# Two-layer multi-mixer transformer with split-precision weight matmuls

A Trainium2 kernel in raw Bass, and a series of changes to it. Each change is traced through the code, then its result is given.

Weights arrive slab by slab: the sync queue loads each slab into `raw`, the scalar engine copies it into `whi`, and the vector engine subtracts to get the remainder `wlo`. For every slab the tensor engine accumulates three products, high times high, high times low and low times high, in columns `0:T` of one of four PSUM banks. The vector engine evacuates the bank and raises `evac`, and the tensor engine waits for the `evac` of the slab four earlier before it reuses a bank. The semaphores `raw0` to `raw3`, `slab_done`, `hi_ready` and `lo_ready` order the rest of that pipeline, while attention, convolution and normalisation work is interleaved as generators such as `beside` and `taps`. Dependent vector instructions are ordered by `link` in unrolled code and by `link_in_loop` in loops, where `loops_end` keeps the running total of `dve_loop_order`.

## The inputs

The reference program's inputs, by name, type and shape:

~~~text
x: float32 [1, 256, 2048]
p: float32 [2, 1, 256, 256]
positions: int32 [1, 256]
g_mix: float32 [2, 2048]
w_in: float32 [2, 2048, 4928]
g_qa: float32 [2, 512]
g_kva: float32 [2, 256]
w_q_up: float32 [2, 512, 768]
w_kv_up: float32 [2, 256, 1024]
g_qn: float32 [2, 192]
g_kn: float32 [2, 192]
w_sc: float32 [2, 3, 512]
w_cf: float32 [2, 31, 512]
b_cf: float32 [2, 512]
g_cf_ln: float32 [2, 512]
b_cf_ln: float32 [2, 512]
g_ret: float32 [2, 4, 128]
w_o: float32 [2, 2048, 2048]
g_ffn: float32 [2, 2048]
w_up: float32 [2, 2048, 11264]
w_ffn_conv: float32 [2, 3, 11264]
w_down: float32 [2, 5632, 2048]
g_pe: float32 [2, 2048]
w_pe: float32 [2, 256, 2048]
w_pg: float32 [2, 2048, 2048]
norm_g_2: float32 [2, 2048]
w_in_2: float32 [2, 2048, 7700]
fox_fb_2: float32 [2, 4]
diff_lam_2: float32 [2, 4, 64]
diff_norm_g_2: float32 [2, 128]
gla_wa2_2: float32 [2, 16, 256]
gla_ba_2: float32 [2, 256]
gla_norm_g_2: float32 [2, 128]
w_out_2: float32 [2, 2048, 2048]
final_norm_g_2: float32 [2048]
~~~

## The kernel

This version passes the check below. Parts that the changes do not touch are left out, as marked.

~~~python
from contextlib import ExitStack
import numpy as np
import concourse.bass as bass
from concourse import mybir
F32 = mybir.dt.float32
F32R = mybir.dt.float32r
I32 = mybir.dt.int32
ALU = mybir.AluOpType
ACT = mybir.ActivationFunctionType
AX = mybir.AxisListType.X
P = 128
T = 256
D = 2048
DC = D // P
L = 2
F = 5632
FC = F // P
NG = 4
GC = FC // NG
HEADS = 4
DVE_CF, POOL_CF = (0, 1), (2, 3)
EPS = 1e-6
RAW = 4
PI = float(np.pi)
LEVELS = (128, 64, 32, 16, 8, 4, 2, 1)
FINE = (16, 8, 4, 2, 1, 0)
A_ZQ, A_ZKV, A_ZKR, A_SCB, A_SCC, A_SCH, A_CFA, A_CFG, A_RQ, A_RK, A_RV, A_RG = (
    0, 512, 768, 832, 1344, 1856, 2368, 2880, 3392, 3648, 3904, 4416)
B_FQ, B_FF, B_FG, B_DQ, B_MQ, B_GQ, B_GA, B_GG = 0, 1536, 1540, 2052, 4100, 6148, 7172, 7188
def rotation(half, group):
    m = np.zeros((P, P), np.float32)
    for base in range(0, P, group):
        for i in range(half):
            m[base + half + i, base + i] = -1.0
            m[base + i, base + half + i] = 1.0
    return m
def rope_rows(rot, group):
    inv = (np.float32(500000.0) ** (-np.arange(0, rot, 2, dtype=np.float32) / np.float32(rot))).astype(np.float32)
    ang = (np.arange(T, dtype=np.float32)[:, None] * inv[None, :]).astype(np.float32)
    cos, sin = np.ones((P, T), np.float32), np.zeros((P, T), np.float32)
    for base in range(0, P, group):
        for i in range(rot):
            cos[base + i] = np.cos(ang[:, i % (rot // 2)].astype(np.float64))
            sin[base + i] = np.sin(ang[:, i % (rot // 2)].astype(np.float64))
    return cos, sin
# ... lines 46 to 69 left out
CONST = constant_blocks()
CONST_AT, CONST_W = {}, 0
# ... lines 72 to 74 left out
TABLES = np.concatenate(rope_rows(16, 64) + rope_rows(32, 128), 1)
for _k, _n in enumerate(("cos_diff", "sin_diff", "cos_moba", "sin_moba")):
    CONST_AT[_n] = (CONST_AT["decay0"][0] + _k * T, T)
VECTORS = (("g_mix", 16), ("g_qa", 4), ("g_kva", 2), ("g_qn", 2), ("g_kn", 2), ("w_sc", 12), ("w_cf", 124),
# ... lines 79 to 81 left out
class Run:
    def __init__(self, name, w, kt, m, count, col, src, k0=0, loop=False):
        self.name, self.w, self.kt, self.m, self.count, self.col = name, w, kt, m, count, col
        self.src, self.k0, self.loop, self.first = src, k0, loop, 0
def build(nc, d, out):
    with ExitStack() as ctx:
        _build(nc, d, out, ctx)
    return nc
def _build(nc, d, out, ctx):
    def sb(name, shape, dt=F32):
        return ctx.enter_context(nc.sbuf_tensor(name, shape, dt))
    x = sb("x", [P, DC, T])
    H = sb("H", [P, DC, 2 * T], F32R)
# ... lines 95 to 121 left out
    area = nc.sbuf_tensor("z", [P, 32, T], F32)
    z = area.__enter__()
    area_y = nc.sbuf_tensor("y", [P, DC, T], F32)
    y = area_y.__enter__()
    area_y.__exit__(None, None, None)
    area_cq = nc.sbuf_tensor("cq", [P, 6, 2 * T], F32R)
# ... lines 128 to 130 left out
    G = ctx.enter_context(nc.sbuf_tensor("G", [P, 2, GC, 2 * T], F32R))
    ctx.enter_context(nc.sbuf_tensor("rest_of_y", [P, 48 * T - 2 * GC * 2 * T], F32))
    bank = [ctx.enter_context(nc.psum_tensor(f"bank{b}", [P, 512], F32)) for b in range(4)]
    pS = ctx.enter_context(nc.psum_tensor("pS", [P, 512], F32))
    pT = ctx.enter_context(nc.psum_tensor("pT", [P, 512], F32))
    pO = ctx.enter_context(nc.psum_tensor("pO", [P, 512], F32))
    pX = ctx.enter_context(nc.psum_tensor("pX", [P, 512], F32))
    aux = [pS, pT, pO, pX]
    sems = {}
    def S(name):
        if name not in sems:
            sems[name] = ctx.enter_context(nc.semaphore(name))
        return sems[name]
    def C(name, a=0, b=None):
        at, w = CONST_AT[name]
        return cst[:, at + a:at + (w if b is None else b)]
# ... lines 147 to 153 left out
    def col(name, l, k=0):
        at = col_at[name, l] + k
        return cols[:, at:at + 1]
# ... lines 157 to 175 left out
    def straight(c0, step=P):
        return lambda i, j: c0 + (i * 4 + j) * step
    runs, by = [], {}
    def add(key, *a, **k):
        r = Run(key, *a, **k)
        r.first = sum(q.count for q in runs)
        runs.append(r)
        by[key] = r
# ... lines 184 to 215 left out
    def run_of(n):
        for r in runs:
            if r.first <= n < r.first + r.count:
                return r
        return None
    def groups(eng, r, tail):
        full = (r.count - tail) // 4 if r.loop else 0
        if full >= 2:
            with eng.Fori(0, full) as i:
                for j in range(4):
                    yield i, j
        else:
            full = 0
        for k in range(4 * full, r.count):
            yield k // 4, k % 4
    def at_run(r, i, j, ahead=0):
        return run_of(r.first + 4 * i + j + ahead) if isinstance(i, int) else r
    Y_ORDER = [[12, 13, 14, 15, 4, 5, 6, 7, 0, 1, 2, 3, 8, 9, 10, 11],
               [12, 13, 14, 15, 0, 1, 2, 3, 4, 5, 6, 7, 8, 9, 10, 11]]
    def zd(k):
        return z[:, (28 + k) % 32, :]
    def decay_at(v):
        return small2[:] if v % 2 == 0 else tmp[:, 2, :]
    def advance(beside, stages=2):
        for _ in range(stages if beside is not None else 0):
            next(beside, None)
    def finish(beside):
        for _ in beside:
            pass
    block = ctx.enter_context(nc.Block())
    @block.sync
    def _(sp):
        xs = d["x"][0].rearrange("(b t) f -> t b f", t=P)
        sp.dma_start(z[:, 0:16, :].rearrange("p (b c) t -> p b (c t)", b=2), xs).then_inc(S("x_in"), 16)
        for r in runs:
            for i, j in groups(sp, r, 0):
# ... lines 252 to 256 left out
                sp.dma_start(raw[:, slot, 0:r.kt * r.m].rearrange("p (k m) -> p k m", m=r.m),
                             src).then_inc(S(f"raw{slot}"), 16)
        sp.wait_ge(S("out_stored"), 16 * 8)
    @block.gpsimd
    def _(pool):
# ... lines 262 to 267 left out
        def square_sum(final):
# ... lines 269 to 273 left out
            if done["tap"]:
                pool.wait_ge(S("cf_pool"), done["tap"])
            for c in range(DC):
                pool.wait_ge(*final(c))
# ... lines 278 to 290 left out
        def slab_of(key):
            return lambda c: (S("evac"), by[key].first + c + 1)
        def activations(l, g):
            r = by["up", l, g]
            base = (l * NG + g) * GC
            pool.wait_ge(S("square_sum"), done["norm"])
            for i, j in groups(pool, r, 2):
                if j % 2 == 0:
                    continue
                pair = 2 * i + j // 2
                pool.wait_ge(S("evac"), r.first + 4 * i + j + 1)
                pool.wait_ge(S("gate_silu"), 1 + base + pair + 1)
                pool.wait_ge(S("g_ready"), 1 + base + pair)
                pool.tensor_tensor(act_f[:], tmp[:, 3, :], tmp[:, 2, :], ALU.mult).then_inc(S("act_f32"), 1)
                pool.wait_ge(S("g_hi"), base + pair + 1)
                gg = G[:, g % 2, bass.ds(pair, 1), :].rearrange("p a t -> p (a t)")
                pool.tensor_tensor(gg[:, T:2 * T], act_f[:], gg[:, 0:T].bitcast(F32),
                                   ALU.subtract).then_inc(S("g_ready"), 1)
        square_sum(lambda c: (S("x_chunk"), c // 2 + 1))
        for l in range(L):
            pool.wait_ge(S("head_out"), 8 * l + HEADS)
            pool.wait_ge(S("square_sum"), done["norm"])
            for c in POOL_CF:
                pool.wait_ge(S("evac"), by["cfa", l].first + c + 1)
                u, o = z[:, 28 + c, :], z[:, 16 + c, :]
                for s in range(31):
                    if done["tap"]:
                        pool.wait_ge(S("cf_pool"), done["tap"])
                    done["tap"] += 1
                    w = col("w_cf", l, (30 - s) * 4 + c).to_broadcast([P, T - s])
                    pool.tensor_tensor(sqtmp[:, s:T], u[:, 0:T - s], w, ALU.mult).then_inc(S("cf_product"), 1)
                    pool.wait_ge(S("cf_product"), done["tap"])
                    before = o[:, s:T] if s else col("b_cf", l, c).to_broadcast([P, T])
                    pool.tensor_tensor(o[:, s:T], before, sqtmp[:, s:T], ALU.add).then_inc(S("cf_pool"), 1)
# ... lines 325 to 333 left out
                for v in range(len(LEVELS)):
                    pool.wait_ge(S("level_exp"), len(LEVELS) * pair + v + 1)
                    if pair or v > 1:
                        pool.wait_ge(S("level_done"), 9 * pair + max(v - 1, 0))
                    if pair and v == 0:
                        pool.wait_ge(S("gla_fine"), 2 * pair)
                    e = decay_at(v)
                    pool.tensor_tensor(w4[:, 2 * (v % 2), :], z[:, 2 + c, :], e, ALU.mult)
                    pool.tensor_tensor(w4[:, 2 * (v % 2) + 1, :], z[:, c, :], e, ALU.mult).then_inc(S("level_ready"), 1)
            square_sum(slab_of(("wout", l)))
    @block.tensor
    def _(pe):
        cnt = {}
        def nth(name):
            cnt[name] = cnt.get(name, 0) + 1
            return cnt[name]
        def run(key, operand=None, beside=None):
            r = by[key]
            for i, j in groups(pe, r, 0):
                n = r.first + j
                pe.wait_ge(S("lo_ready"), n + 4 * i + 1)
                if not (isinstance(i, int) and n + 4 * i < 4):
                    pe.wait_ge(S("evac"), n + 4 * i - 3)
                b = bank[n % 4]
                for k in range(r.kt):
                    if k == r.kt * 6 // 8:
                        advance(beside, 1)
                    if operand is not None and (isinstance(i, int) and i == 0 and j == 0 or r.loop and j == 0):
                        operand(k)
                    w = slice(k * r.m, (k + 1) * r.m)
                    o = b[0:r.m, 0:T]
                    pe.matmul(o, whi[:, n % 2, w], r.src[:, k, 0:T], start=k == 0, stop=False)
                    pe.matmul(o, whi[:, n % 2, w], r.src[:, k, T:2 * T], start=False, stop=False)
                    last = pe.matmul(o, wlo[:, n % 2, w], r.src[:, k, 0:T], start=False, stop=k == r.kt - 1)
                last.then_inc(S("slab_done"), 1)
                advance(beside, 1)
        def transposed(pieces):
            for rnd in range(0, len(pieces), 4):
                k = nth("setup_round")
                if k > 4:
                    pe.wait_ge(S("x_chunk"), k - 4)
                for q, piece in enumerate(pieces[rnd:rnd + 4]):
                    last = pe.transpose(aux[(k - 1) % 4][:, q * P:(q + 1) * P], piece, C("ident"))
                last.then_inc(S("setup_turn"), 1)
        def norm_sum():
            k = nth("norm")
            pe.wait_ge(S("square_sum"), k)
            pe.matmul(pX[:, 0:T], ones[:], sqacc[:], start=True, stop=True).then_inc(S("norm_sum"), 1)
        def norm_beside():
            yield
            norm_sum()
            yield
        def h_ready(base):
            return lambda c: pe.wait_ge(S("h_ready"), base + c + 1)
        def y_ready(base, block_):
            return lambda c: pe.wait_ge(S("h_ready"), base + Y_ORDER[block_].index(c) + 1)
        def sum_features(src, chunks, dst, wait, rows_=P):
            pe.wait_ge(*wait)
            for c in range(chunks):
                last = pe.matmul(dst, ones[0:rows_, :], src(c), start=c == 0, stop=c == chunks - 1)
            last.then_inc(S("feature_sum"), 1)
        def token_sums(srcs):
            for s, parts in enumerate(srcs):
                for t in range(2):
                    for m, (src, n) in enumerate(parts):
                        last = pe.matmul(pX[:, 2 * s + t:2 * s + t + 1], src[0:n, t * P:(t + 1) * P], ones[0:n, 0:1],
                                         start=m == 0, stop=m == len(parts) - 1, skip_group_check=True)
            last.then_inc(S("feature_sum"), 1)
        def spread(n):
            pe.wait_ge(S("inverted"), nth("spread"))
            for c in range(n):
                last = pe.matmul(pX[:, c * P:(c + 1) * P], inv_rms[:, c:c + 1].to_broadcast([P, P]), C("ident"),
                                 start=True, stop=True, skip_group_check=True)
            last.then_inc(S("spread"), 1)
        def head_sum():
            pe.wait_ge(S("head_sq"), nth("head_sq"))
            token_sums([[(small2, P)]])
        def scores(pairs, wait):
            k = nth("scores")
            pe.wait_ge(*wait)
            if k > 1:
                pe.wait_ge(S("masked"), k - 1)
            for a, b, q0, w in ((0, P, 0, P), (P, 3 * P, P, T)):
                for m, (q, kk) in enumerate(pairs):
                    last = pe.matmul(pS[:, a:b], q[:, q0:q0 + P], kk[:, 0:w], start=m == 0, stop=m == len(pairs) - 1)
            last.then_inc(S("scores"), 1)
        def turn_probs(unit):
            k = nth("turn")
            pe.wait_ge(S("probs"), k)
            for b in range(3):
                last = pe.transpose(pT[:, b * P:(b + 1) * P], soft[:, unit, b * P:(b + 1) * P], C("ident"))
            last.then_inc(S("probs_turned"), 1)
        def turn_v(v):
            k = nth("turn_v")
            if k > 1:
                pe.wait_ge(S("head_out"), k - 1)
            for b in range(2):
                last = pe.transpose(pO[:, T + b * P:T + (b + 1) * P], v[:, b * P:(b + 1) * P], C("ident"))
            last.then_inc(S("v_turned"), 1)
        def prob_v():
            k = nth("pv")
            pe.wait_ge(S("probT"), k)
            pe.wait_ge(S("vtok"), k)
            pe.matmul(pO[:, 0:T], vtok[:, 0:P], probT[:, 0:T], start=True, stop=False)
            pe.matmul(pO[:, P:T], vtok[:, P:T], probT[:, T:384], start=False, stop=True).then_inc(S("head_pv"), 1)
        def rotate(mats, wait):
            pe.wait_ge(*wait)
            for o, (lhs, src) in enumerate(mats):
                last = pe.matmul(pX[0:lhs.shape[1], o * T:(o + 1) * T], lhs, src, start=o == 0, stop=True,
                                 skip_group_check=True)
            last.then_inc(S("rotated"), 1)
        def free_rotate(lhs, src):
            k = nth("rope")
            if k > 1:
                pe.wait_ge(S("rope_done"), k - 1)
            pe.matmul(pX[:, 0:T], lhs, src, start=True, stop=True).then_inc(S("rotated"), 1)
        def heads(qkv, fox=None):
            def first(h):
                q, kk, _ = qkv[h]
                if fox is None:
                    scores([(q, kk)], (S("rope_done"), cnt["ropes"]))
                else:
                    fox_scores(h, q, kk, fox)
# ... lines 457 to 478 left out
        def ret_heads(l):
            yield
            yield
            pe.wait_ge(S("evac"), by["ret", l].first + 4)
            for h in range(2):
                for s in range(2):
# ... lines 485 to 514 left out
            def sums():
                pe.wait_ge(S("mla_sq"), nth("mla"))
                token_sums([[(w4[:, 2 * m, :], P), (w4[:, 2 * m + 1, :], 64)] for m in range(2)])
# ... lines 518 to 539 left out
        def ropes(lhs, key, chunk):
            pe.wait_ge(S("head_out"), cnt["pv"])
            for c in range(8):
                pe.wait_ge(S("evac"), by[key].first + c + 1)
                free_rotate(lhs, z[:, (chunk + c) % 32, :])
                yield
            cnt["ropes"] = cnt["rope"]
        def gla_heads(l):
            yield
            yield
            for c in range(2):
                pe.wait_ge(S("evac"), by["glaa", l].first + 1)
                pe.wait_ge(S("tables_in"), 32)
                last = pe.matmul(pX[:, c * T:(c + 1) * T], wa2[:, l, c * P:(c + 1) * P], small[0:16, :],
# ... lines 554 to 596 left out
        def fox_heads(l):
            yield
            yield
            yield
            yield
            yield from heads([(z[:, 12 + h, :], z[:, 16 + h, :], z[:, 20 + h, :]) for h in range(HEADS)], l)
            yield from ropes(C("rot_diff"), ("diff", l), 28)
# ... lines 604 to 606 left out
            def first(h, s):
                q, kk = zd(h)[64 * s:64 * s + 64], zd(4 + h)[64 * s:64 * s + 64]
                scores([(q, kk)], (S("rope_done"), cnt["ropes"]))
# ... lines 610 to 702 left out
    def _(act):
        cnt = {}
        def nth(name):
            cnt[name] = cnt.get(name, 0) + 1
            return cnt[name]
        def link(ins):
            k = nth("link")
            ins.then_inc(S("act_order"), 1)
            act.wait_ge(S("act_order"), k)
        def split_hi(r, i, j, ahead):
            rr = at_run(r, i, j, ahead)
            if rr is None:
                return
            n = r.first + j + ahead
            w = rr.kt * rr.m
            act.wait_ge(S(f"raw{n % RAW}"), 16 * (n // RAW + 1 + i))
            act.activation(whi[:, n % 2, 0:w], raw[:, n % RAW, 0:w], ACT.Copy).then_inc(S("hi_ready"), 1)
        def run(key, beside=None):
            r = by[key]
            for i, j in groups(act, r, 2):
                act.wait_ge(S("slab_done"), r.first + j + 4 * i + 1)
                split_hi(r, i, j, 2)
                yield i, j
                advance(beside)
        def root(dst, src, mean):
            act.activation(dst, src, ACT.Sqrt, scale=mean, bias=eps[:]).then_inc(S("root"), 1)
        def norm():
            act.wait_ge(S("norm_sum"), nth("norm"))
            act.activation(rms[:], pX[:, 0:T], ACT.Sqrt, scale=1.0 / D, bias=eps[:]).then_inc(S("rms"), 1)
        def h_hi(src, name, base):
            for c in range(DC):
                if name:
                    act.wait_ge(S(name), base + c + 1)
                act.activation(H[:, c, 0:T], src(c), ACT.Copy).then_inc(S("h_hi"), 1)
        def y_hi(block_, lo, hi):
            for c in Y_ORDER[block_][lo:hi]:
                act.activation(H[:, c, 0:T], y[:, c, :], ACT.Copy).then_inc(S("h_hi"), 1)
        def norm_h():
            k = nth("norm_h")
            norm()
            h_hi(lambda c: tmp[:, c % 4, :], "h_f32", DC * (k - 1))
        def x_hi(g, l, name, base):
            for c in range(DC):
                act.wait_ge(S(name), base + (c // 2 + 1 if name == "x_chunk" else c + 1))
                act.activation(H[:, c, 0:T], x[:, c, :], ACT.Copy, scale=col(g, l, c)).then_inc(S("h_hi"), 1)
        def exp_rows(unit):
            k = nth("exp")
            act.wait_ge(S("row_max"), k)
            for b, (lo, hi) in enumerate(((0, P), (P, 384))):
                last = act.activation(soft[:, unit, lo:hi], soft[:, unit, lo:hi], ACT.Exp,
                                      bias=stat[:, 4 * unit + b:4 * unit + b + 1],
                                      accum_out=stat[:, 4 * unit + 2 + b:4 * unit + 3 + b])
            last.then_inc(S("exp"), 1)
        def take_probs():
            k = nth("take")
            act.wait_ge(S("probs_turned"), k)
            if cnt["v"] > 1:
                act.wait_ge(S("head_pv"), cnt["v"] - 1)
            act.activation(probT[:], pT[:, 0:384], ACT.Copy).then_inc(S("probT"), 1)
        def take_v():
            k = nth("v")
            act.wait_ge(S("v_turned"), k)
            if k > 1:
                act.wait_ge(S("head_pv"), k - 1)
            act.activation(vtok[:], pO[:, T:2 * T], ACT.Copy).then_inc(S("vtok"), 1)
        def square_head():
            act.wait_ge(S("head_pv"), cnt["v"])
            act.activation(small2[:], pO[:, 0:T], ACT.Square).then_inc(S("head_sq"), 1)
        def root_head():
            act.wait_ge(S("feature_sum"), nth("fs"))
            root(rstd[:, 0:T], pX[:, 0:T], 1.0 / P)
        def root_tokens(columns, mean):
            act.wait_ge(S("feature_sum"), nth("fs"))
            if "spread" in cnt:
                act.wait_ge(S("spread"), cnt["spread"])
            nth("spread")
            root(inv_rms[:, 0:columns], pX[:, 0:columns], mean)
# ... lines 780 to 790 left out
        def gates(key, chunk, first=0, beside=None):
            for i, j in run(key, beside):
                k = 4 * i + j
                if k >= first:
                    act.wait_ge(S("evac"), by[key].first + k + 1)
                    act.activation(z[:, (chunk + k) % 32, :], z[:, (chunk + k) % 32, :],
                                   ACT.Silu).then_inc(S("gate"), 1)
        def ret_heads(l):
# ... lines 799 to 810 left out
            yield
            act.wait_ge(S("evac"), by["zkr", l].first + 1)
            act.activation(w4[:], z[:, 0:4, :], ACT.Square).then_inc(S("lora_sq"), 1)
            yield
# ... lines 815 to 825 left out
        def mla_heads(l):
            def squares(h):
                if h:
                    act.wait_ge(S("mla_rope"), cnt["mla"])
                act.activation(w4[:, 0, :], z[:, h, :], ACT.Square)
                act.activation(w4[0:64, 1, :], z[0:64, 4 + h, :], ACT.Square)
                act.activation(w4[:, 2, :], z[:, 8 + 2 * h, :], ACT.Square)
                act.activation(w4[0:64, 3, :], small[0:64, :], ACT.Square).then_inc(S("mla_sq"), 1)
            act.wait_ge(S("evac"), by["kv", l].first + 8)
            squares(0)
            yield
# ... lines 837 to 888 left out
        def fox_heads(l):
            act.wait_ge(S("fox_x"), l + 1)
            f = w4[0:HEADS, :, :]
            link(act.activation(f[:, 2, :], small2[0:HEADS, :], ACT.Abs))
            link(act.activation(f[:, 2, :], f[:, 2, :], ACT.Exp, scale=-1.0))
            act.activation(f[:, 2, :], f[:, 2, :], ACT.Ln, bias=1.0).then_inc(S("fox_ln"), 1)
            yield
            yield
            yield from heads()
# ... lines 898 to 917 left out
        for part, tile, v, w in vector_loads():
            act.dma_start(zc[part:part + v.shape[0], tile * P:tile * P + w], v).then_inc(S("vec_in"), 16)
        act.dma_start(z[:, 20:24, :].rearrange("p (l b) f -> p l b f", l=L)[:, 0],
                      d["p"][0, 0].rearrange("(b t) f -> t b f", t=P)).then_inc(S("p_in"), 16)
# ... lines 922 to 940 left out
        for l in range(L):
            gates(("ret", l), 16, 8)
            beside = ret_heads(l)
            for key in ("zq", "zkr", "cfg", "cfa"):
                for i, j in run((key, l), beside):
                    if key == "cfg":
                        act.wait_ge(S("evac"), by["cfg", l].first + 4 * i + j + 1)
                        act.activation(z[:, 8 + 4 * i + j, :], z[:, 8 + 4 * i + j, :],
                                       ACT.Sigmoid).then_inc(S("cf_gate"), 1)
# ... lines 950 to 959 left out
            act.activation(z[:, 20:24, :], z[:, 16:20, :], ACT.Square).then_inc(S("cf_sq"), 1)
            act.wait_ge(S("evac"), by["sc", l].first + 12)
            act.wait_ge(S("head_out"), 8 * (l + 1))
            y_hi(0, 0, 12)
# ... lines 964 to 974 left out
            for g in range(NG + 1):
                if g < NG:
                    base = (l * NG + g) * GC
                    for i, j in run(("up", l, g)):
                        pair = base + 2 * i + j // 2
                        if j % 2 == 0:
                            act.wait_ge(S("evac"), by["up", l, g].first + 4 * i + j + 1)
                            act.activation(tmp[:, 2, :], tmp[:, 1, :], ACT.Silu).then_inc(S("gate_silu"), 1)
                        else:
                            act.wait_ge(S("act_f32"), 1 + pair + 1)
                            act.activation(G[:, g % 2, bass.ds(2 * i + j // 2, 1), 0:T].rearrange("p a t -> p (a t)"),
                                           act_f[:], ACT.Copy).then_inc(S("g_hi"), 1)
                if g:
                    for _ in run(("down", l, g - 1)):
                        pass
            x_hi("g_pe", l, "evac", by["down", l, NG - 1].first)
            for _ in run(("pe", l)):
                pass
            norm()
            for i, j in run(("pg", l)):
                act.wait_ge(S("evac"), by["pg", l].first + 4 * i + j + 1)
                act.activation(tmp[:, 1, :], tmp[:, 0, :], ACT.Sigmoid).then_inc(S("pe_gate"), 1)
            x_hi(*(("g_mix", 1) if l == 0 else ("norm_g_2", 0)), "gated", DC * l)
            norm()
# ... lines 999 to 1002 left out
        for l in range(L):
# ... lines 1004 to 1026 left out
            if l == 0:
                x_hi("norm_g_2", 1, "evac", by["wout", l].first)
            norm()
        for rnd in range(8):
            act.wait_ge(S("final_evac"), rnd + 1)
            act.dma_start(out[0].rearrange("(b t) f -> t b f", t=P)[:, :, 2 * rnd * P:(2 * rnd + 2) * P],
                          raw[:, rnd // 4, (rnd % 4) * 512:(rnd % 4 + 1) * 512].rearrange(
                              "p (b f) -> p b f", b=2)).then_inc(S("out_stored"), 16)
    @block.vector
    def _(dve):
        cnt = {}
        def nth(name):
            cnt[name] = cnt.get(name, 0) + 1
            return cnt[name]
        def link(ins, name="dve_order"):
            k = nth(name)
            ins.then_inc(S(name), 1)
            dve.wait_ge(S(name), k)
        def split_lo(r, i, j, ahead):
            rr = at_run(r, i, j, ahead)
            if rr is None:
                return
            n = r.first + j + ahead
            w = rr.kt * rr.m
            dve.wait_ge(S("hi_ready"), n + 4 * i + 1)
            dve.tensor_tensor(wlo[:, n % 2, 0:w], raw[:, n % RAW, 0:w], whi[:, n % 2, 0:w].bitcast(F32),
                              ALU.subtract).then_inc(S("lo_ready"), 1)
        def run(key, beside=None):
            r = by[key]
            for i, j in groups(dve, r, 2):
                dve.wait_ge(S("slab_done"), r.first + j + 4 * i + 1)
                yield i, j, bank[(r.first + j) % 4]
                split_lo(r, i, j, 2)
                advance(beside)
        def to_z(key, chunk, m=P, scaled=True, beside=None):
            for i, j, b in run(key, beside):
                o = z[0:m, (chunk + 4 * i + j) % 32, :]
                if scaled:
                    dve.tensor_tensor(o, b[0:m, 0:T], rms[0:m, :], ALU.mult).then_inc(S("evac"), 1)
                else:
                    dve.tensor_copy(o, b[0:m, 0:T]).then_inc(S("evac"), 1)
        def rooted(n=T, o=0):
            dve.wait_ge(S("root"), nth("root"))
            link(dve.reciprocal(rstd[:, o:o + n], rstd[:, o:o + n]))
        def inverse():
            dve.wait_ge(S("rms"), nth("rms"))
            link(dve.reciprocal(rms[:], rms[:]))
        def invert(columns):
            dve.wait_ge(S("root"), nth("root"))
            dve.reciprocal(inv_rms[:, 0:columns], inv_rms[:, 0:columns]).then_inc(S("inverted"), 1)
        def norm_h(g, l):
            inverse()
            k0 = DC * (nth("norm_h") - 1)
            h0 = DC * (nth("h") - 1)
            def rest(c):
                dve.wait_ge(S("h_hi"), h0 + c + 1)
                dve.tensor_tensor(H[:, c, T:2 * T], tmp[:, c % 4, :], H[:, c, 0:T].bitcast(F32),
                                  ALU.subtract).then_inc(S("h_ready"), 1)
            for c in range(DC):
                dve.scalar_tensor_tensor(tmp[:, c % 4, :], x[:, c, :], col(g, l, c), rms[:],
                                         ALU.mult, ALU.mult).then_inc(S("h_f32"), 1)
                if c:
                    dve.wait_ge(S("h_f32"), k0 + c)
                    rest(c - 1)
            dve.wait_ge(S("h_f32"), k0 + DC)
            rest(DC - 1)
        def x_lo(g, l):
            h0 = DC * (nth("h") - 1)
            for c in range(DC):
                dve.wait_ge(S("h_hi"), h0 + c + 1)
                dve.scalar_tensor_tensor(H[:, c, T:2 * T], x[:, c, :], col(g, l, c), H[:, c, 0:T].bitcast(F32),
                                         ALU.mult, ALU.subtract).then_inc(S("h_ready"), 1)
        def scaled(dst, b, m=P):
            return dve.tensor_tensor(dst, b[0:m, 0:T], rms[0:m, :], ALU.mult)
        def y_lo(block_, lo, hi):
            for k in range(lo, hi):
                c = Y_ORDER[block_][k]
                dve.wait_ge(S("h_hi"), DC * cnt["h"] + k + 1)
                dve.tensor_tensor(H[:, c, T:2 * T], y[:, c, :], H[:, c, 0:T].bitcast(F32),
                                  ALU.subtract).then_inc(S("h_ready"), 1)
        def residual(key):
            for i, j, b in run(key):
                xc = x[:, bass.ds(4 * i + j, 1), :].rearrange("p a t -> p (a t)")
                dve.tensor_tensor(xc, xc, b[:, 0:T], ALU.add).then_inc(S("evac"), 1)
        def link_in_loop(ins, i, j, per=1, at=0):
            k = cnt.get("looplink", 0) + (4 * i + j) * per + at + 1
            ins.then_inc(S("dve_loop_order"), 1)
            dve.wait_ge(S("dve_loop_order"), k)
        def loops_end(r, per=1):
            cnt["looplink"] = cnt.get("looplink", 0) + r.count * per
        def mask_max(unit, scale):
            k = nth("mask")
            dve.wait_ge(S("scores"), k)
            link(dve.scalar_tensor_tensor(soft[:, unit, :], pS[:, 0:384], scale, C("causal"), ALU.mult, ALU.add),
                 "masked")
            dve.tensor_reduce(stat[:, 8:9], soft[:, unit, 0:P], AX, ALU.max)
            link(dve.tensor_reduce(stat[:, 9:10], soft[:, unit, P:384], AX, ALU.max))
            link(dve.tensor_scalar(stat[:, 4 * unit:4 * unit + 2], stat[:, 8:10], -1.0, None, ALU.mult), "row_max")
        def probs(lam=None, unit=0):
            if lam is None:
                dve.wait_ge(S("exp"), nth("expw"))
                link(dve.reciprocal(stat[:, 10:12], stat[:, 4 * unit + 2:4 * unit + 4]))
                dve.tensor_scalar(soft[:, unit, 0:P], soft[:, unit, 0:P], stat[:, 10:11], None, ALU.mult)
                dve.tensor_scalar(soft[:, unit, P:384], soft[:, unit, P:384], stat[:, 11:12], None,
                                  ALU.mult).then_inc(S("probs"), 1)
            else:
                nth("expw")
                dve.wait_ge(S("exp"), nth("expw"))
                dve.reciprocal(stat[:, 10:12], stat[:, 2:4])
                link(dve.reciprocal(stat[:, 12:14], stat[:, 6:8]))
                for b, (lo, hi) in enumerate(((0, P), (P, 384))):
                    dve.tensor_scalar(soft[:, 0, lo:hi], soft[:, 0, lo:hi], stat[:, 10 + b:11 + b], None, ALU.mult)
                    link(dve.tensor_scalar(soft[:, 1, lo:hi], soft[:, 1, lo:hi], stat[:, 12 + b:13 + b], lam,
                                           ALU.mult, ALU.mult))
                dve.tensor_tensor(soft[:, 0, :], soft[:, 0, :], soft[:, 1, :], ALU.add).then_inc(S("probs"), 1)
        def head_out(dst, gate=None):
            k = nth("out")
            dve.wait_ge(S("head_pv"), k)
            if gate is None:
                dve.tensor_copy(dst, pO[:, 0:T]).then_inc(S("head_out"), 1)
            else:
                dve.wait_ge(S("gate"), nth("gate"))
                dve.tensor_tensor(dst, pO[:, 0:T], gate, ALU.mult).then_inc(S("head_out"), 1)
        def head_normed(dst, gate, g, scale=1.0):
            nth("out")
            dve.wait_ge(S("spread"), nth("spread"))
            dve.wait_ge(S("gate"), nth("gate"))
            link(dve.scalar_tensor_tensor(sq2[:], gate, g, pX[:, 0:T], ALU.mult, ALU.mult))
            dve.scalar_tensor_tensor(dst, pO[:, 0:T], scale, sq2[:], ALU.mult, ALU.mult).then_inc(S("head_out"), 1)
        sq2 = tmp[:, 0, :]
        def rope(src, cos, sin, px, rows_=P):
            link(dve.tensor_tensor(tmp[0:rows_, 1, :], px, sin, ALU.mult))
            link(dve.tensor_tensor(src, src, cos, ALU.mult))
            return dve.tensor_tensor(src, src, tmp[0:rows_, 1, :], ALU.add)
        def heads(outs, scale):
            mask_max(0, scale)
# ... lines 1163 to 1187 left out
            def normed(h):
                head_normed(y[:, 12 + h, :], z[:, 24 + h, :], col("g_ret", l, h))
# ... lines 1190 to 1252 left out
        def ropes(cos, sin, chunk):
            for c in range(8):
                dve.wait_ge(S("rotated"), nth("rot"))
                link(rope(z[:, (chunk + c) % 32, :], cos, sin, pX[:, 0:T]), "rope_done")
                yield
# ... lines 1258 to 1328 left out
            def normed(h):
                head_normed(y[:, 4 + h, :], zd(12 + h), col("diff_norm_g_2", l), 1.0 - li)
# ... lines 1331 to 1383 left out
        for l in range(L):
            for s in range(2):
                link(dve.tensor_tensor(z[:, 28, 0:64], lamw[:, l, 2 * s, :], lamw[:, l, 2 * s + 1, :], ALU.mult))
                link(dve.tensor_reduce(lamv[:, 2 * l + s:2 * l + s + 1], z[:, 28, 0:64], AX, ALU.add), "lam_sums")
        dve.wait_ge(S("lam_exp"), 1)
        for l in range(L):
# ... lines 1390 to 1398 left out
        for l in range(L):
# ... lines 1400 to 1402 left out
            for i, j, b in run(("zkr", l), beside):
                scaled(small[0:64, :], b, 64).then_inc(S("evac"), 1)
            to_z(("cfg", l), 8, beside=beside)
            for i, j, b in run(("cfa", l), beside):
                c = 4 * i + j
                dve.wait_ge(S("cf_gate"), 4 * l + c + 1)
                link(scaled(z[:, 28 + c, :], b))
                dve.tensor_tensor(z[:, 28 + c, :], z[:, 28 + c, :], z[:, 8 + c, :], ALU.mult).then_inc(S("evac"), 1)
            finish(beside)
            taps = cf_taps(l)
            to_z(("qn", l), 0, P, False)
            to_z(("qr", l), 4, 64, False)
            to_z(("kv", l), 8, P, False)
            beside = mla_heads(l)
            for i, j, b in run(("sc", l), beside):
                k = 4 * i + j
                advance(taps, 8)
                if k < 8:
                    scaled(y[:, 4 + k, :] if k < 4 else z[:, 20 + k, :], b).then_inc(S("evac"), 1)
                else:
                    c = k - 8
                    link(scaled(tmp[:, 3, :], b))
                    u, o = z[:, 24 + c, :], tmp[:, 2, :]
                    link(dve.tensor_tensor(u, u, tmp[:, 3, :], ALU.mult))
                    link(dve.tensor_scalar(o, u, col("w_sc", l, 8 + c), None, ALU.mult))
                    for s in (1, 2):
                        link(dve.scalar_tensor_tensor(o[:, s:T], u[:, 0:T - s], col("w_sc", l, (2 - s) * 4 + c),
                                                      o[:, s:T], ALU.mult, ALU.add))
                    dve.tensor_tensor(y[:, 4 + c, :], y[:, 4 + c, :], o, ALU.mult).then_inc(S("evac"), 1)
            finish(taps)
            finish(beside)
            dve.wait_ge(S("feature_sum"), (4 + 2 + 4 + 2) * l + 4 + 2 + 4 + 1)
            for c in range(4):
                o = z[:, 16 + c, :]
                link(dve.scalar_tensor_tensor(o, pX[:, 0:T], -1.0 / 512, o, ALU.mult, ALU.add), "cf_centred")
            y_lo(0, 0, 12)
            rooted()
            for c in range(4):
                o = z[:, 16 + c, :]
                dve.scalar_tensor_tensor(o, o, col("g_cf_ln", l, c), rstd[:, 0:T],
                                         ALU.mult, ALU.mult).then_inc(S("cf_scaled"), 1)
            y_lo(0, 12, 16)
            nth("h")
            residual(("wo", l))
            norm_h("g_ffn", l)
            for g in range(NG + 1):
                if g < NG:
                    base = (l * NG + g) * GC
                    wc = col_at["w_ffn_conv", l] + g * GC
                    for i, j, b in run(("up", l, g)):
                        pr = 2 * i + j // 2
                        s = j % 2
                        tap = [cols[:, bass.ds(wc + t * 2 * FC + s * FC + pr, 1)] for t in range(3)]
                        o = tmp[:, 1, :] if s == 0 else tmp[:, 3, :]
                        dve.wait_ge(S("act_f32" if s else "gate_silu"), 1 + base + pr)
                        link_in_loop(dve.tensor_scalar(o, b[:, 0:T], tap[2], None, ALU.mult), i, j, 2, 0)
                        link_in_loop(dve.scalar_tensor_tensor(o[:, 1:T], b[:, 0:T - 1], tap[1], o[:, 1:T],
                                                              ALU.mult, ALU.add), i, j, 2, 1)
                        dve.scalar_tensor_tensor(o[:, 2:T], b[:, 0:T - 2], tap[0], o[:, 2:T],
                                                 ALU.mult, ALU.add).then_inc(S("evac"), 1)
                    loops_end(by["up", l, g], 2)
                if g:
                    residual(("down", l, g - 1))
            x_lo("g_pe", l)
            for i, j, b in run(("pe", l)):
                dve.tensor_copy(z[:, bass.ds(4 * i + j, 1), :].rearrange("p a t -> p (a t)"),
                                b[:, 0:T]).then_inc(S("evac"), 1)
            inverse()
            for i, j, b in run(("pg", l)):
                k = 4 * i + j
                dve.tensor_tensor(tmp[:, 0, :], b[:, 0:T], rms[:], ALU.mult).then_inc(S("evac"), 1)
                dve.wait_ge(S("pe_gate"), DC * l + k + 1)
                zc = z[:, bass.ds(k, 1), :].rearrange("p a t -> p (a t)")
                xc = x[:, bass.ds(k, 1), :].rearrange("p a t -> p (a t)")
                link_in_loop(dve.tensor_tensor(tmp[:, 2, :], tmp[:, 1, :], zc, ALU.mult), i, j)
                dve.tensor_tensor(xc, xc, tmp[:, 2, :], ALU.add).then_inc(S("gated"), 1)
            loops_end(by["pg", l])
            x_lo(*(("g_mix", 1) if l == 0 else ("norm_g_2", 0)))
            inverse()
        for l in range(L):
            to_z(("gla", l), 0)
            for i, j, b in run(("glaa", l)):
                scaled(small[0:16, :], b, 16).then_inc(S("evac"), 1)
            to_z(("glag", l), 8)
            beside = gla_heads(l)
            to_z(("fox", l), 12, beside=beside)
            for i, j, b in run(("foxf", l), beside):
                scaled(small[0:HEADS, :], b, HEADS).then_inc(S("evac"), 1)
            to_z(("foxg", l), 24, beside=beside)
            finish(beside)
            beside = fox_heads(l)
            to_z(("diff", l), 28, beside=beside)
            finish(beside)
            beside = diff_heads(l)
            to_z(("moba", l), 12, beside=beside)
            finish(beside)
            for k, _ in enumerate(heads([(y[:, 8 + h, :], z[:, 24 + h, :]) for h in range(HEADS)], P ** -0.5)):
                y_lo(1, k, min(k + 1, 12))
            y_lo(1, 12, 16)
            nth("h")
            residual(("wout", l))
            if l == 0:
                x_lo("norm_g_2", 1)
                inverse()
        inverse()
        for c in range(DC):
            dve.scalar_tensor_tensor(z[:, c, :], x[:, c, :], col("final_norm_g_2", 0, c), rms[:],
                                     ALU.mult, ALU.mult).then_inc(S("final_chunk"), 1)
        for rnd in range(8):
# ... lines 1512 to 1514 left out
def kernel(**inputs):
    import concourse.bacc as bacc
    from concourse.bass_utils import run_bass_kernel_spmd
    nc = bacc.Bacc("TRN2", target_bir_lowering=False, num_devices=1)
    arrays, aps = {}, {}
    constants = {"const": np.concatenate(list(CONST.values()), 1), "tables": TABLES}
    for name, a in {**inputs, **constants}.items():
        a = np.ascontiguousarray(a)
        arrays[f"in_{name}"] = a
        aps[name] = nc.dram_tensor(f"in_{name}", a.shape, mybir.dt.from_np(a.dtype), kind="ExternalInput").ap()
    out = nc.dram_tensor("out_0", (1, T, D), F32, kind="ExternalOutput").ap()
    build(nc, aps, out)
    r = run_bass_kernel_spmd(nc, [arrays], core_ids=[0])
    return r.results[0]["out_0"]
~~~

## The check

Each version is built for the chip and then run in the instruction-level simulator with its race detector on. The run must end, and the outputs must be finite and agree with the reference within bounds. A version can fail by a data race (a PSUM bank conflict among them), a semaphore race, a deadlock, NaN or inf, wrong values, a read of memory that it has not written, or a refusal by the build. The simulator fills memory that was never written with NaN and refuses most reads of bytes that still belong to an earlier tile.

## Change 1, to the kernel above

This one passes the check and is taken as given; a later change starts from it.

~~~diff
--- before.py
+++ after.py
@@ -361,10 +361,9 @@
                     if operand is not None and (isinstance(i, int) and i == 0 and j == 0 or r.loop and j == 0):
                         operand(k)
                     w = slice(k * r.m, (k + 1) * r.m)
-                    o = b[0:r.m, 0:T]
-                    pe.matmul(o, whi[:, n % 2, w], r.src[:, k, 0:T], start=k == 0, stop=False)
-                    pe.matmul(o, whi[:, n % 2, w], r.src[:, k, T:2 * T], start=False, stop=False)
-                    last = pe.matmul(o, wlo[:, n % 2, w], r.src[:, k, 0:T], start=False, stop=k == r.kt - 1)
+                    pe.matmul(b[0:r.m, :], whi[:, n % 2, w], r.src[:, k, :], start=k == 0, stop=False)
+                    last = pe.matmul(b[0:r.m, 0:T], wlo[:, n % 2, w], r.src[:, k, 0:T], start=False,
+                                     stop=k == r.kt - 1)
                 last.then_inc(S("slab_done"), 1)
                 advance(beside, 1)
         def transposed(pieces):
@@ -1058,13 +1057,16 @@
                 yield i, j, bank[(r.first + j) % 4]
                 split_lo(r, i, j, 2)
                 advance(beside)
+        def folded(dst, b, m=P):
+            return dve.tensor_reduce(dst, b[0:m, :].rearrange("p (h t) -> p t h", h=2), AX, ALU.add)
         def to_z(key, chunk, m=P, scaled=True, beside=None):
             for i, j, b in run(key, beside):
                 o = z[0:m, (chunk + 4 * i + j) % 32, :]
                 if scaled:
-                    dve.tensor_tensor(o, b[0:m, 0:T], rms[0:m, :], ALU.mult).then_inc(S("evac"), 1)
+                    link(folded(o, b, m))
+                    dve.tensor_tensor(o, o, rms[0:m, :], ALU.mult).then_inc(S("evac"), 1)
                 else:
-                    dve.tensor_copy(o, b[0:m, 0:T]).then_inc(S("evac"), 1)
+                    folded(o, b, m).then_inc(S("evac"), 1)
         def rooted(n=T, o=0):
             dve.wait_ge(S("root"), nth("root"))
             link(dve.reciprocal(rstd[:, o:o + n], rstd[:, o:o + n]))
@@ -1097,7 +1099,8 @@
                 dve.scalar_tensor_tensor(H[:, c, T:2 * T], x[:, c, :], col(g, l, c), H[:, c, 0:T].bitcast(F32),
                                          ALU.mult, ALU.subtract).then_inc(S("h_ready"), 1)
         def scaled(dst, b, m=P):
-            return dve.tensor_tensor(dst, b[0:m, 0:T], rms[0:m, :], ALU.mult)
+            link(folded(dst, b, m))
+            return dve.tensor_tensor(dst, dst, rms[0:m, :], ALU.mult)
         def y_lo(block_, lo, hi):
             for k in range(lo, hi):
                 c = Y_ORDER[block_][k]
@@ -1465,18 +1468,18 @@
                     residual(("down", l, g - 1))
             x_lo("g_pe", l)
             for i, j, b in run(("pe", l)):
-                dve.tensor_copy(z[:, bass.ds(4 * i + j, 1), :].rearrange("p a t -> p (a t)"),
-                                b[:, 0:T]).then_inc(S("evac"), 1)
+                folded(z[:, bass.ds(4 * i + j, 1), :].rearrange("p a t -> p (a t)"), b).then_inc(S("evac"), 1)
             inverse()
             for i, j, b in run(("pg", l)):
                 k = 4 * i + j
-                dve.tensor_tensor(tmp[:, 0, :], b[:, 0:T], rms[:], ALU.mult).then_inc(S("evac"), 1)
+                link_in_loop(folded(tmp[:, 0, :], b), i, j, 2, 0)
+                dve.tensor_tensor(tmp[:, 0, :], tmp[:, 0, :], rms[:], ALU.mult).then_inc(S("evac"), 1)
                 dve.wait_ge(S("pe_gate"), DC * l + k + 1)
                 zc = z[:, bass.ds(k, 1), :].rearrange("p a t -> p (a t)")
                 xc = x[:, bass.ds(k, 1), :].rearrange("p a t -> p (a t)")
-                link_in_loop(dve.tensor_tensor(tmp[:, 2, :], tmp[:, 1, :], zc, ALU.mult), i, j)
+                link_in_loop(dve.tensor_tensor(tmp[:, 2, :], tmp[:, 1, :], zc, ALU.mult), i, j, 2, 1)
                 dve.tensor_tensor(xc, xc, tmp[:, 2, :], ALU.add).then_inc(S("gated"), 1)
-            loops_end(by["pg", l])
+            loops_end(by["pg", l], 2)
             x_lo(*(("g_mix", 1) if l == 0 else ("norm_g_2", 0)))
             inverse()
         for l in range(L):
~~~

## Change 2, on top of change 1

This one passes the check and is taken as given; later changes start from it.

~~~diff
--- before.py
+++ after.py
@@ -1099,8 +1099,7 @@
                 dve.scalar_tensor_tensor(H[:, c, T:2 * T], x[:, c, :], col(g, l, c), H[:, c, 0:T].bitcast(F32),
                                          ALU.mult, ALU.subtract).then_inc(S("h_ready"), 1)
         def scaled(dst, b, m=P):
-            link(folded(dst, b, m))
-            return dve.tensor_tensor(dst, dst, rms[0:m, :], ALU.mult)
+            return dve.tensor_tensor(dst, b[0:m, 0:T], rms[0:m, :], ALU.mult)
         def y_lo(block_, lo, hi):
             for k in range(lo, hi):
                 c = Y_ORDER[block_][k]
@@ -1110,7 +1109,9 @@
         def residual(key):
             for i, j, b in run(key):
                 xc = x[:, bass.ds(4 * i + j, 1), :].rearrange("p a t -> p (a t)")
-                dve.tensor_tensor(xc, xc, b[:, 0:T], ALU.add).then_inc(S("evac"), 1)
+                link_in_loop(dve.tensor_tensor(xc, xc, b[:, 0:T], ALU.add), i, j)
+                dve.tensor_tensor(xc, xc, b[:, T:2 * T], ALU.add).then_inc(S("evac"), 1)
+            loops_end(by[key])
         def link_in_loop(ins, i, j, per=1, at=0):
             k = cnt.get("looplink", 0) + (4 * i + j) * per + at + 1
             ins.then_inc(S("dve_loop_order"), 1)
@@ -1458,12 +1459,15 @@
                         tap = [cols[:, bass.ds(wc + t * 2 * FC + s * FC + pr, 1)] for t in range(3)]
                         o = tmp[:, 1, :] if s == 0 else tmp[:, 3, :]
                         dve.wait_ge(S("act_f32" if s else "gate_silu"), 1 + base + pr)
-                        link_in_loop(dve.tensor_scalar(o, b[:, 0:T], tap[2], None, ALU.mult), i, j, 2, 0)
-                        link_in_loop(dve.scalar_tensor_tensor(o[:, 1:T], b[:, 0:T - 1], tap[1], o[:, 1:T],
-                                                              ALU.mult, ALU.add), i, j, 2, 1)
-                        dve.scalar_tensor_tensor(o[:, 2:T], b[:, 0:T - 2], tap[0], o[:, 2:T],
+                        f = tmp[:, 0, :]
+                        dve.wait_ge(S("evac"), by["up", l, g].first + 4 * i + j)
+                        link_in_loop(folded(f, b), i, j, 3, 0)
+                        link_in_loop(dve.tensor_scalar(o, f, tap[2], None, ALU.mult), i, j, 3, 1)
+                        link_in_loop(dve.scalar_tensor_tensor(o[:, 1:T], f[:, 0:T - 1], tap[1], o[:, 1:T],
+                                                              ALU.mult, ALU.add), i, j, 3, 2)
+                        dve.scalar_tensor_tensor(o[:, 2:T], f[:, 0:T - 2], tap[0], o[:, 2:T],
                                                  ALU.mult, ALU.add).then_inc(S("evac"), 1)
-                    loops_end(by["up", l, g], 2)
+                    loops_end(by["up", l, g], 3)
                 if g:
                     residual(("down", l, g - 1))
             x_lo("g_pe", l)
~~~

## Change 3, on top of change 2

~~~diff
--- before.py
+++ after.py
@@ -1099,7 +1099,8 @@
                 dve.scalar_tensor_tensor(H[:, c, T:2 * T], x[:, c, :], col(g, l, c), H[:, c, 0:T].bitcast(F32),
                                          ALU.mult, ALU.subtract).then_inc(S("h_ready"), 1)
         def scaled(dst, b, m=P):
-            return dve.tensor_tensor(dst, b[0:m, 0:T], rms[0:m, :], ALU.mult)
+            link(folded(dst, b, m))
+            return dve.tensor_tensor(dst, dst, rms[0:m, :], ALU.mult)
         def y_lo(block_, lo, hi):
             for k in range(lo, hi):
                 c = Y_ORDER[block_][k]
~~~

The change makes `scaled` fold both bank halves into `dst`, wait on that through `link`, and then multiply `dst` by `rms` in place. Two things are to be checked: whether every evacuation of a bank now includes both halves exactly once, and whether the `link` inside `scaled` waits for the right `dve_order` count at every call, including calls that are themselves wrapped in `link`.

In the version it starts from, a bank's columns `0:T` hold the `whi` and `wlo` products with the high half of `r.src`, and columns `T:2 * T` the `whi` product with the low half. `to_z`, the `up` loop, `pe` and `pg` call `folded`, and `residual` adds each half once. `scaled` now folds too, then multiplies the sum by `rms` once. Its callers raise `evac` on the multiply or a later instruction, after `link` has seen the fold complete, so a bank cannot be rewritten under the fold.

`link` takes `k = nth(name)`, adds one increment to `ins` and waits for `k`. In `link(scaled(z[:, 28 + c, :], b))` the argument is built first: the fold takes count q and is waited for, then the multiply takes q + 1.

These numbers are fixed at build time, so the callers must be unrolled. `zkr`, `glaa` and `foxf` are 64, 16 and 4 columns wide, one slab each; `cfa` has four slabs, too few for a loop; `sc` branches in Python on `if k < 8`. Each increment thus meets its own wait.

Verdict: it passes the check.

Result: the version passed the check.

## Change 4, on top of change 2

~~~diff
--- before.py
+++ after.py
@@ -1099,7 +1099,8 @@
                 dve.scalar_tensor_tensor(H[:, c, T:2 * T], x[:, c, :], col(g, l, c), H[:, c, 0:T].bitcast(F32),
                                          ALU.mult, ALU.subtract).then_inc(S("h_ready"), 1)
         def scaled(dst, b, m=P):
-            return dve.tensor_tensor(dst, b[0:m, 0:T], rms[0:m, :], ALU.mult)
+            link(folded(dst, b, m))
+            return dve.tensor_tensor(dst, dst, rms[0:m, :], ALU.mult)
         def y_lo(block_, lo, hi):
             for k in range(lo, hi):
                 c = Y_ORDER[block_][k]
@@ -1460,7 +1461,6 @@
                         o = tmp[:, 1, :] if s == 0 else tmp[:, 3, :]
                         dve.wait_ge(S("act_f32" if s else "gate_silu"), 1 + base + pr)
                         f = tmp[:, 0, :]
-                        dve.wait_ge(S("evac"), by["up", l, g].first + 4 * i + j)
                         link_in_loop(folded(f, b), i, j, 3, 0)
                         link_in_loop(dve.tensor_scalar(o, f, tap[2], None, ALU.mult), i, j, 3, 1)
                         link_in_loop(dve.scalar_tensor_tensor(o[:, 1:T], f[:, 0:T - 1], tap[1], o[:, 1:T],
~~~

The change makes `scaled` fold both bank halves before its multiply, and removes the `evac` wait ahead of the fold into `tmp[:, 0, :]` in the `up` loop. Two things are to be checked: whether the previous slab's last read of `tmp[:, 0, :]` is ordered before `folded` overwrites it, and whether every `link` in `scaled` waits for the count its own fold brings.

The last instruction of an `up` slab reads `f[:, 0:T - 2]`, which is `tmp[:, 0, :]`, and raises only `evac`. The three `dve_loop_order` waits of that slab cover the fold, the `tensor_scalar` and the first `scalar_tensor_tensor`, not this read. Before the next fold writes `tmp[:, 0, :]`, the vector engine waits for `hi_ready`, `slab_done` and then `act_f32` or `gate_silu`.

Take slab 1 of a run. Its `act_f32` threshold `1 + base + pr` speaks of the previous pair, so it does not cover slab 0's last read. `slab_done` does not either, because for slab 1 the tensor engine's `run` waits for the `evac` of the slab four earlier and for a `lo_ready` raised before slab 0's read, and the scalar engine raises `hi_ready` before it waits for slab 0's `evac`. So no semaphore orders slab 0's read before slab 1's overwrite.

In `scaled`, each fold takes the next `dve_order` count and waits for it before the multiply, so that place holds. The skill's VectorE page reports that one intervening instruction removed a same-engine stale read, and the `wlo` subtract intervenes here; the check's detector still requires a semaphore.

Verdict: it fails with a data race.

Result: the version failed with a data race.

~~~text
RaceCondition: Single-core race (core 0)
WRITE(tmp) without proper synchronization with prior op READ(tmp) which is DVE instruction #545, but this WRITE is only synchronized with DVE instructions through #544.
Prior Instruction I-21241 : DVE TensorScalarPtr out=[dt.float32@tmp_set+258:[[1024, 128], [1, 254]]] in=[dt.float32@tmp_set:[[1024, 128], [1, 254]], dt.float32@cols_set:R[DVE_tmp_21246][[1024, 128], [1, 1]], dt.float32@tmp_set+258:[[1024, 128], [1, 254]]] op0=AluOpType.mult reverse0=False op1=AluOpType.add reverse1=False apply_transpose=False is_tensor_scalar_addr=False is_scalar_tensor_tensor=True is_tensor_tensor_scan=False negate_second_output=False  update:S[evac]++1
[cut]
~~~

## Change 5, on top of change 2

~~~diff
--- before.py
+++ after.py
@@ -1099,7 +1099,8 @@
                 dve.scalar_tensor_tensor(H[:, c, T:2 * T], x[:, c, :], col(g, l, c), H[:, c, 0:T].bitcast(F32),
                                          ALU.mult, ALU.subtract).then_inc(S("h_ready"), 1)
         def scaled(dst, b, m=P):
-            return dve.tensor_tensor(dst, b[0:m, 0:T], rms[0:m, :], ALU.mult)
+            link(folded(dst, b, m))
+            return dve.tensor_tensor(dst, dst, rms[0:m, :], ALU.mult)
         def y_lo(block_, lo, hi):
             for k in range(lo, hi):
                 c = Y_ORDER[block_][k]
@@ -1476,8 +1477,7 @@
             inverse()
             for i, j, b in run(("pg", l)):
                 k = 4 * i + j
-                link_in_loop(folded(tmp[:, 0, :], b), i, j, 2, 0)
-                dve.tensor_tensor(tmp[:, 0, :], tmp[:, 0, :], rms[:], ALU.mult).then_inc(S("evac"), 1)
+                dve.tensor_tensor(tmp[:, 0, :], b[:, 0:T], rms[:], ALU.mult).then_inc(S("evac"), 1)
                 dve.wait_ge(S("pe_gate"), DC * l + k + 1)
                 zc = z[:, bass.ds(k, 1), :].rearrange("p a t -> p (a t)")
                 xc = x[:, bass.ds(k, 1), :].rearrange("p a t -> p (a t)")
~~~

The change makes `scaled` fold both bank halves, and replaces the `pg` loop's linked fold with one multiply of columns `0:T` by `rms`. Two things are to be checked: whether each `dve_loop_order` wait left in the `pg` loop, with `per` 2 and `at` 1, is reached by the increments made, and whether `tmp[:, 0, :]` receives every product the gate needs.

In the version it starts from, a `pg` slab made two increments of `dve_loop_order`: one on the fold with `at` 0, one on the multiply into `tmp[:, 2, :]` with `at` 1. The new first multiply raises only `evac`. Let B be the total on entry; `residual` books one per slab and the `up` loops three, each equal to what they make, so the semaphore also reads B.

In slab 0 `evac` lets the scalar engine raise `pe_gate`, and the vector engine passes that wait. The linked multiply lifts the semaphore to B + 1, and its wait is for B + 0 * 2 + 1 + 1 = B + 2. The next adder is slab 1's multiply, behind this wait. `gated` and `split_lo` are behind it as well, so the tensor engine lacks `lo_ready` for the third slab and the scalar engine lacks the second slab's `evac`.

`tmp[:, 0, :]` now takes columns `0:T` only, so the gate misses the `whi` product with the low half in `T:2 * T`. That would alter values, but the queue stops in slab 0, before any output exists.

Verdict: it deadlocks.

Result: the version deadlocked.

~~~text
DeadlockException: Deadlock detected!
simulate(): machine quiescent with 9 timeline(s) still parked — deadlock:
  Core 0: DVE waits for an instruction of its own.
  The program has branches, so an instruction said to be still to come may never run.
  Core 0: DVE is stuck at I-22618 (RegisterAlu, just before kernel.py:1485): dve_loop_order (Sem192) is 345 and must be >= 346. DVE I-22604 (TensorTensor, kernel.py:1484) adds 1 on each pass of its loop, and DVE is stuck in that loop at I-22618; 143 more instructions would add to it.
  Core 0: PL is stuck at I-2514 (TensorTensor, kernel.py:280): gated (Sem122) is 0 and must be >= 1. DVE I-22616 (TensorTensor, kernel.py:1485) would add 1, but comes 1 instruction after I-22618, where DVE is stuck; 15 more instructions would add to it.
[cut]
~~~
